# A change to a kernel

A Trainium2 kernel in raw Bass. Each change is traced through the code before it is run; then its result is given, and at the end why.

## The inputs

From the reference program:

~~~python
D_MODEL = 1024
BATCH = 1
SEQ = 256
DEPTH = 2
N_Q_HEADS = 8
N_KV_HEADS = 2
HEAD_DIM = 64
Q_GROUP = N_Q_HEADS // N_KV_HEADS
WINDOW = 128
BLOCK = 128
ROPE_THETA = 500000.0
ROT_DIM = HEAD_DIM // 4
ATTN_WIDTH = N_Q_HEADS * HEAD_DIM
KV_WIDTH = N_KV_HEADS * HEAD_DIM
NEG_INF = -1e30
CONV_WIDTH = D_MODEL // 2
CONV_K = 3
SSM_WIDTH = D_MODEL // 2
SSM_GROUP = 16
SSM_GROUPS = SSM_WIDTH // SSM_GROUP
SSM_STATE = 64
DT_MIN = 1e-3
DT_MAX = 1e-1
N_BRANCH = 3
GATE_WIDTH = N_BRANCH * D_MODEL
FFN_HIDDEN = -(-8 * D_MODEL // (3 * 256)) * 256
NORM_EPS = 1e-6
IN_SIZES = (ATTN_WIDTH, KV_WIDTH, KV_WIDTH, CONV_WIDTH, CONV_WIDTH, CONV_WIDTH, SSM_WIDTH, GATE_WIDTH)
IN_COLS = sum(IN_SIZES)
IN_SPLITS = tuple(int(v) for v in np.cumsum(IN_SIZES)[:-1])
EPS = 1e-6
CHUNK = 128
RET_HEADS = 4
RET_DK = 256
RET_DV = 512
RET_QK = RET_HEADS * RET_DK
RET_V = RET_HEADS * RET_DV
ROPE_BASE = 10000.0
SSD_INNER = 2 * D_MODEL
SSD_HEADDIM = 64
SSD_GROUPS = 4
SSD_STATE = 128
def setup_inputs(seed=0):
    out = dict(first_inputs(seed))
    for name, value in second_inputs(seed + 1).items():
        if name != "x":
            out[name + "_2"] = value
    return out
def setup_inputs(seed=0):
    import zlib
    import numpy as np
    out = dict(_drawn_inputs(seed))
    spreads = {}
    factors = {'b_gate': 5.222,
     'attn_sinks': 2.931,
     'ssm_a_re': 8.0,
     'ssm_b_re': 3.067,
     'ssm_b_im': 3.123,
     'ssm_c_re': 3.103,
     'ssm_c_im': 3.126,
     'conv_b_2': 2.879,
     'd_skip_2': 5.741,
     'ssd_norm_w_2': 3.835,
     'norm_ffn_w_2': 2.796,
     'final_norm_w_2': 2.89}
    for name, (base, spread) in spreads.items():
        noise = np.random.default_rng([zlib.crc32(name.encode()), seed]).standard_normal(out[name].shape)
        drawn = base * np.exp(spread * noise) if base else spread * noise
        out[name] = __import__('jax').numpy.asarray(drawn.astype(out[name].dtype))
    for name, factor in factors.items():
        out[name] = (out[name] * factor).astype(out[name].dtype)
    return out
~~~

## The kernel

This version passes the check below. Parts that the changes do not touch are left out, as marked.

~~~python
from contextlib import ExitStack
import concourse.bass as bass
from concourse import mybir
ALU = mybir.AluOpType
ACT = mybir.ActivationFunctionType
AX_X = mybir.AxisListType.X
F32 = mybir.dt.float32
F32R = mybir.dt.float32r
BF16 = mybir.dt.bfloat16
P = 128
T = 256
D = 1024
KD = D // P
DEPTH = 2
EPS = 1e-6
SLAB = 1024
RING = 4
AHEAD = 3
FF = 22
# ... lines 20 to 27 left out
PAIRS = 16
PC = 32
# ... lines 30 to 47 left out
for _name, _n in (("g_mix", KD), ("g_ffn", KD), ("b_gate", 24), ("conv_w", 3 * N1), ("d", N1),
                  ("sink", HEADS), ("a_re", PAIRS), ("a_im", PAIRS), ("log_dt", PAIRS),
                  ("b_re", PAIRS * PC), ("b_im", PAIRS * PC), ("c_re", PAIRS * PC), ("c_im", PAIRS * PC)):
# ... lines 51 to 147 left out
        23: (("scores", 0), ("scores", 1), ("mask", 0), ("scores", 2), ("mask", 1), ("mask", 2)),
        24: (("turn",),),
        25: (("scores", 3), ("mask", 3)),
        26: (("scores", 4), ("scores", 5)),
        27: (("mask", 4),),
        28: (("out_power", 0), ("scores", 6)),
        29: (("mask", 5), ("mask", 6)),
        30: (("scores", 7), ("out_power", 1), ("mask", 7)),
        31: (("maxima",),),
        32: (("out_power", 2), ("out_power", 3)),
        35: (("softmax",), ("normalize",), ("cx",), ("ssm_y",)),
        36: (("pt", 0), ("pt", 1), ("pt_copy", 0), ("pt_copy", 1)),
        37: (("pv", 0), ("pv", 1), ("pv_copy", 0)),
        38: (("pt", 2), ("pt", 3), ("pt_copy", 2), ("pt_copy", 3), ("pv", 2), ("pv", 3), ("pv_lo", 0), ("pv_lo", 1)),
        39: (("pv_copy", 1), ("pt", 4), ("pt", 5), ("pt_copy", 4), ("pt_copy", 5)),
        40: (("pv", 4), ("pv", 5), ("pv_copy", 2), ("pt", 6), ("pt", 7), ("pt_copy", 6), ("pt_copy", 7)),
        41: (("gelu",), ("gelu_lo",), ("pv_lo", 2)),
        43: (("pv_lo", 3),),
        44: (("pv", 6), ("pv", 7), ("pv_copy", 3)),
    },
)
def tasks1(n):
    return [t for i in range(FI0) for t in (("slab", i),) + ORDER1[n].get(i, ())]
def tasks2():
    after = {0: ("mean",), 1: ("roots",), 2: ("tok",), 3: ("h", 0), 4: ("h", 1), 5: ("h", 2), 6: ("h", 3), 7: ("lows",),
             8: ("plain",), 9: ("moved",), 10: ("dt",), 11: ("dt_copy",), 12: ("dt_rows",), 13: ("softplus",)}
    out = []
    for i in range(X20):
        out.append(("slab", i))
        if i in after:
            out.append(after[i])
        if i == 4:
            out.append(("values", 0))
        if i == 13:
            out.append(("dt_act",))
    ret = {}
    for h in range(RH):
        for n, step in ((1, "ret_s"), (3, "ret_y"), (4, "ret_a"), (6, "ret_m")):
            ret[6 * h + n] = (step, h)
    for n in range(XB):
        out.append(("slab", X20 + n))
        if n in ret:
            out.append(ret[n])
        if n == 19:
            out.append(("ret_rs", 0, 3))
    for b in range(NI):
        out.append(("slab", GR20 + b))
        if b == 0:
            out.append(ret[XB])
        if b == 2:
            out.append(("ret_rs", 3, 4))
        if b == 3:
            out.append(("dt_sums",))
        if b % 2:
            out.append(("xdt", b // 2))
    after = {}
    for b in range(NI):
        i = RO_S + 3 * (b // 2) + b % 2
        after.setdefault(i, []).extend([("sums", b)] if b % 2 == 0 else [])
        after.setdefault(i + 1, []).extend([("sums", b + 1)] if b % 2 == 0 else [])
        after.setdefault(i, []).append(("pair", b))
        after.setdefault(i + 1 + b % 2, []).extend([("pair_y", b), ("z_mul", b)])
        after.setdefault(i + 2 + b % 2, []).append(("z_sq", b))
        if b % 4 == 3:
            after.setdefault(i + 3, []).append(("z_a", b // 4))
            after.setdefault(i + (6 if b < NI - 1 else 5), []).append(("z_m", b // 4))
            after.setdefault(i + (7 if b < NI - 1 else 6), []).append(("z_rs", b // 4))
    for g in range(SG):
        after.setdefault(Z20 + 3 + 3 * g, []).append(("cb", g))
    for j, i in enumerate(Z_SLOTS):
        after.setdefault(i, []).append(("z_norm", j))
    for j, i in reversed(list(enumerate(Z_SLOTS))):
        after.setdefault(i + 1, []).insert(0, ("z_cast", j))
    after.setdefault(Z_SLOTS[-1] + 1, []).append(("z_low", NI - 1))
    for i in range(Z20, FI_S2):
        out += [("slab", i)] + after.get(i, [])
    return out
P_N = max(P1_N, P2_N)
P_FIRST = 2 * KD
C1_FIRST = C1["rope_c"][0]
# ... lines 228 to 245 stand in the diff
        work_at = top[0]
        work = place("work", [P, KD, T])
        norm_at = top[0]
        root = place("root", [P, T])
        rinv = place("rinv", [P, T])
        rtmp = place("rtmp", [P, T])
        zpad_at = top[0]
        zpad = place("zpad", [P, 8 + T])
        sel = place("sel", [P, SH], F32R)
        c1_at = top[0]
        c1 = place("c1", [P, C1_N])
        p_at = top[0]
        p1 = place("p1", [P, P_N])
        fac = place("fac", [P, 2 * STEP, PAIRS])
# ... lines 260 to 273 stand in the diff
        vrow = in_arena("vrow", 33792, [P, 2, P])
        prob = in_arena("prob", 34816, [P, HEADS, TRI])
        zs = in_arena("zs", 47104, [P, 2, PAIRS, CH])
        tm = in_arena("tm", 55296, [P, 2, PAIRS * CH])
        xst = in_arena("xst", 63488, [P, 2, PAIRS, CH])
        cab = in_arena("cab", 71680, [P, 2, PAIRS, PC])
        turn = in_arena("turn", 75776, [P, 2, PAIRS, CH])
        decay = in_arena("decay", 83968, [P, PAIRS, CH])
        probt = in_arena("probt", 88064, [P, 2, TRI])
        vt = in_arena("vt", 88064, [P, T])
        o_hi = in_arena("o_hi", 91136, [P, N1, T], F32R)
        o_lo = in_arena("o_lo", 95232, [P, N1, T], F32R)
        ccx = in_arena("ccx", 99328, [P, 2, T])
        cy = in_arena("cy", 101376, [P, 2, T])
        branch = in_arena("branch", 75776, [P, 2, 2 * T])
        cv_hi = in_arena("cv_hi", 103424, [P, N1, T], F32R)
        cv_lo = in_arena("cv_lo", 107520, [P, N1, T], F32R)
        ysg = in_arena("ysg", 55296, [P, N1, T])
        ys_hi = in_arena("ys_hi", 59392, [P, N1, T], F32R)
        ys_lo = in_arena("ys_lo", 47104, [P, N1, T], F32R)
        glu = in_arena("glu", 51200, [P, 2, 2 * T])
        yv = in_arena("yv", 34816, [P, N1, T])
        yv_hi = in_arena("yv_hi", 38912, [P, N1, T], F32R)
        yv_lo = in_arena("yv_lo", 43008, [P, N1, T], F32R)
        bt = in_arena("bt", 55296, [P, 2, PAIRS, P])
        bs = [in_arena("bs_re", 16384, [P, PAIRS, STEP, PC]), in_arena("bs_im", 91136, [P, PAIRS, STEP, PC])]
# ... lines 300 to 307 stand in the diff
        soft = place("soft", [P, 10, 2, HEADS], at=work_at + 4096)
        qt = in_arena("qt", 0, [P, 2 * RH, T])
        kt = in_arena("kt", 8192, [P, 2 * RH, T])
        vr = in_arena("vr", 16384, [P, 2, NI * P])
        r_hi = in_arena("r_hi", 0, [P, NI, T], F32R)
        r_lo = in_arena("r_lo", 16384, [P, NI, T], F32R)
        sgs = in_arena("sgs", 16384, [P, KD, T])
        m_hi = in_arena("m_hi", 0, [P, KD, T], F32R)
        m_lo = in_arena("m_lo", 8192, [P, KD, T], F32R)
        rp = in_arena("rp", 32768, [P, 2, TRI])
        rdec = in_arena("rdec", 35840, [P, RH, TRI])
        lseg = in_arena("lseg", 41984, [P, 2, TRI])
        xs = in_arena("xs", 45056, [P, NI, T])
        xdt = in_arena("xdt", 61440, [P, 2, NI * P])
        sq2 = in_arena("sq2", 61440, [P, 4, T])
        sqz = in_arena("sqz", 35840, [P, 4, T])
        s_hi = in_arena("s_hi", 61440, [P, NI, T], F32R)
        yr = in_arena("yr", 77824, [P, NI, T])
        s_lo = in_arena("s_lo", 77824, [P, NI, T], F32R)
        zq = in_arena("zq", 32768, [P, T])
        mt = in_arena("mt", 94208, [P, 2, TRI])
        wdt_hi = in_arena("wdt_hi", 94208, [P, KD, SH], F32R)
        wdt_lo = in_arena("wdt_lo", 95232, [P, KD, SH], F32R)
        cv = in_arena("cv", 97280, [P, 2, T])
        sums = in_arena("sums", 97280, [P, TRI], F32R)
        dth = in_arena("dth", 99328, [P, T])
        ms = in_arena("ms", 99328, [P, 4, T])
        rr = in_arena("rr", 103424, [P, 4, T])
        sg = in_arena("sg", 107520, [P, 2, T])
        pr = in_arena("pr", 109568, [P, 2, T])
        dts = place("dts", [P, 12, 2, SH], at=norm_at)
        bc = place("bc", [P, 2, SG, T], at=work_at)
        c2 = place("c2", [P, C2_N], at=c1_at + 4 * C1["rope_c"][0])
        p2 = p1
        cbm = place("cbm", [P, SG, TRI], at=p_at + 4 * P2_N)
        above_at = c1_at + 4 * (C1["rope_c"][0] + C2_N)
        above = place("above", [P, P], BF16, at=above_at)
        unit = place("unit", [P, P], BF16, at=above_at + 2 * P)
        assert P2_N + SG * TRI <= P1_N and C2_N + P <= C1_N - C1["rope_c"][0]
        def par1(name, a=0, b=None):
            lo, hi = P1[name]
            return p1[:, lo + a:hi if b is None else lo + b]
        def par2(name, a=0, b=None):
            lo, hi = P2[name]
            return p2[:, lo + a:hi if b is None else lo + b]
        def con1(name):
            return c1[:, C1[name][0]:C1[name][1]]
        def con2(name):
            return c2[:, C2[name][0]:C2[name][1]]
        acc = [ctx.enter_context(nc.psum_tensor(f"acc{i}", [P, 512], F32)) for i in range(4)]
        mid = [ctx.enter_context(nc.psum_tensor(f"mid{i}", [P, 512], F32)) for i in range(4)]
        def sem(name):
            return ctx.enter_context(nc.semaphore(name))
        landed = [sem(f"landed{i}") for i in range(RING)]
        hi_done = sem("hi_done")
        lo_v = sem("lo_v")
        used = sem("used")
        out = [sem(f"out{i}") for i in range(4)]
        consts = sem("consts")
        tables_in = sem("tables_in")
        gains_in = sem("gains_in")
        x_in = [sem(f"x_in{j}") for j in range(2)]
        start_hi = sem("start_hi")
        start_lo = sem("start_lo")
        v_sum = sem("v_sum")
        sum_ok = sem("sum_ok")
        v_gain2 = sem("v_gain2")
        sqm_ok = sem("sqm_ok")
        v_sumb = sem("v_sumb")
        sumb_ok = sem("sumb_ok")
        meanb_ok = sem("meanb_ok")
        v_m2 = sem("v_m2")
        logb_ok = sem("logb_ok")
        rootb_ok = sem("rootb_ok")
        v_normb = sem("v_normb")
        pe_tok = sem("pe_tok")
        a_tok = sem("a_tok")
        consts2 = sem("consts2")
        decays = sem("decays")
        params = sem("params")
# ... lines 388 to 486 left out
        class Layer:
            def __init__(self, second, n):
# ... lines 489 to 493 left out
                self.ffn = n * FF + (DEPTH * FF if second else 0)
        def wait_used(eng, at, i):
            eng.wait_ge(used, at.slab + (i + 1 + RING))
# ... lines 497 to 510 left out
        def _(sp):
# ... lines 512 to 518 left out
            for slot in range(2, RING):
# ... lines 520 to 522 left out
            with sp.Fori(1, TOTAL // RING + 1) as it:
                for slot in range(RING):
                    sp.wait_ge(lo_v, it * RING + (slot + 1 - RING))
                    load(it * RING + slot, slot)
# ... lines 527 to 531 left out
            for slot in range(RING):
                sp.wait_ge(landed[slot], 16 * (TOTAL // RING + 1))
# ... lines 534 to 537 left out
        def _(pe):
# ... lines 539 to 549 left out
            def products(at, i, dst, col, width, ks, hi, lo, first=True, last=True, need=None):
                slot = i % RING
                for j, k in enumerate(ks):
# ... lines 553 to 555 left out
                    wh, wl = w_hi[:, slot, a:a + P], w_lo[:, slot, a:a + P]
# ... lines 557 to 560 left out
            def slab_normed(at, i, t):
                weights_of(at, i)
                bank(at, t)
                slot, dst = i % RING, acc[t % 4][:, 0:T]
                for k in range(KD):
                    a = slice(k * P, k * P + P)
                    pe.wait_ge(hhi_ok, at.split * 4 + (k // 2 + 1))
                    mm(dst, w_hi[:, slot, a], h_hi[:, k, :], start=k == 0, stop=False)
                    mm(dst, w_lo[:, slot, a], h_hi[:, k, :], start=False, stop=False)
                for k in range(KD):
                    pe.wait_ge(h_ok, at.split * 4 + (k // 2 + 1))
                    last = mm(dst, w_hi[:, slot, k * P:k * P + P], h_lo[:, k, :], start=False, stop=k == KD - 1)
                last.then_inc(used, 1)
            def slab_raw(at, i, t, ready_hi, ready_lo):
                weights_of(at, i)
                bank(at, t)
                slot, dst = i % RING, acc[t % 4][:, 0:T]
                for k in range(KD):
                    a = slice(k * P, k * P + P)
                    pe.wait_ge(ready_hi, at.split * KD + (k + 1))
                    mm(dst, w_hi[:, slot, a], g_hi[:, k, :], start=k == 0, stop=False)
                    mm(dst, w_lo[:, slot, a], g_hi[:, k, :], start=False, stop=False)
                for k in range(KD):
                    pe.wait_ge(ready_lo, at.split * KD + (k + 1))
                    last = mm(dst, w_hi[:, slot, k * P:k * P + P], g_lo[:, k, :], start=False, stop=k == KD - 1)
# ... lines 586 to 590 left out
            def part_k4(at, i, t, ks, hi, lo, need=None):
                slot = i % RING
                for k in ks:
                    if need is not None:
                        need(k)
                    for b in range(2):
                        dst = acc[t % 4][:, b * T:(b + 1) * T]
                        a = k * 2 * P + b * P
                        wh, wl = w_hi[:, slot, a:a + P], w_lo[:, slot, a:a + P]
# ... lines 600 to 607 left out
            def mixed_slabs(at, i):
                for ks in ((0, 1, 2, 3), (4, 5), (6, 7)):
                    for n in range(3):
# ... lines 611 to 613 left out
                        slot, dst = (i + n) % RING, acc[(i + n) % 4][:, 0:T]
                        for k in ks:
                            pe.wait_ge(v_mlo, at.n * 4 + (k // 2 + 1))
                            wh, wl = w_hi[:, slot, k * P:(k + 1) * P], w_lo[:, slot, k * P:(k + 1) * P]
# ... lines 618 to 628 left out
            def slab_rows(at, i):
                c, j = divmod(i - V20, 4)
                weights_of(at, i)
                for r in range(2):
# ... lines 633 to 636 left out
                    for b in range(2):
                        k = 2 * j + b
                        wh = w_hi[:, i % RING, b * VCOLS:(b + 1) * VCOLS]
                        wl = w_lo[:, i % RING, b * VCOLS:(b + 1) * VCOLS]
# ... lines 641 to 643 left out
                        hh, hl = g_hi[:, k, r * P:(r + 1) * P], g_lo[:, k, r * P:(r + 1) * P]
# ... lines 645 to 648 left out
            def ffn(at, second):
                si, ti, so, to = ffn_layout(second)
                slab_raw(at, si, ti, gain_hi, gain_lo)
                for j in range(1, 4):
                    slab_k8(at, si + j, ti + j, None, g_hi, g_lo)
                    if j == 1:
                        mean(at, 1)
                with pe.Fori(1, FF // 2) as it:
                    now = Later(at, it, 4, 4)
                    for j in range(4):
                        slab_k8(now, si + j, ti + j, None, g_hi, g_lo)
                def act_ready(k):
                    pe.wait_ge(ff_lo, at.ffn + (k + 1))
                for n in range(KD):
                    slabs_long(at, so + 3 * n, to + n, 3, FF, f_hi, f_lo, act_ready if n == 0 else None)
# ... lines 664 to 679 left out
            def s5_lag(at):
# ... lines 681 to 683 left out
                for pair in range(PAIRS):
                    for i in range(STEP):
                        dst = mid[0][PC * i:PC * i + PC, pair * PC:(pair + 1) * PC]
                        mm(dst, bs[0][:, pair, i, :], cab[:, 0, pair, :], start=True, stop=False, tile_position=(0, PC * i))
                        last = mm(dst, bs[1][:, pair, i, :], cab[:, 1, pair, :], start=False, stop=True,
                                  tile_position=(0, PC * i))
                last.then_inc(pe_lag, 1)
            def s5_in(at, j):
# ... lines 692 to 697 left out
                for part in range(2):
                    for blk in range(N1):
                        cols = slice((part * N1 + blk) * CH, (part * N1 + blk + 1) * CH)
                        for c in range(4):
                            rows = slice(PC * c, PC * c + PC)
                            last = mm(mid[q][rows, cols], bt[:, part, 4 * blk + q, rows], u4[:, blk, q, :], start=True, stop=True,
                                      tile_position=(0, PC * c))
                last.then_inc(pe_bu, 1)
            def s5_out(at):
# ... lines 707 to 710 left out
                for blk in range(N1):
                    for j in range(STEP):
                        for q in range(4):
                            pair = blk * 4 + q
                            at_col = (blk % 2) * T + j * CH
                            dst = mid[2 + blk // 2][PC * q:PC * q + PC, at_col:at_col + CH]
                            mm(dst, lag[:, pair, j, :], u4[:, blk, q, :], start=True, stop=False, tile_position=(0, PC * q))
                            mm(dst, ce[0][:, pair, j, :], xst[:, 0, pair, :], start=False, stop=False, tile_position=(0, PC * q))
                            last = mm(dst, ce[1][:, pair, j, :], xst[:, 1, pair, :], start=False, stop=True,
                                      tile_position=(0, PC * q))
# ... lines 721 to 768 left out
            def first_slab(at, i):
                if i == 0:
                    slab_raw(at, i, i, start_hi, start_lo)
                elif i < K0:
                    slab_k8(at, i, i, None, g_hi, g_lo)
# ... lines 774 to 796 left out
            pe.sem_inc(used, RING)
# ... lines 798 to 1009 left out
        def _(act):
            def split(at, i):
                slot = i % RING
                act.wait_ge(landed[slot], (at.slab // RING + (i // RING + 1)) * 16)
                act.wait_ge(used, at.slab + (i + 1))
                nc.scalar.copy(w_hi[:, slot, :], w_raw[:, slot, :]).then_inc(hi_done, 1)
# ... lines 1016 to 1021 left out
            def gained(at, second, b):
                gain = (par2 if second else par1)("g_ffn", b, b + 1)
                wait_x(act, at, second, 1, b)
                nc.scalar.activation(g_hi[:, b, :], x[:, b, :], ACT.Identity, scale=gain).then_inc(gain_hi, 1)
# ... lines 1026 to 1045 left out
            def raw(gain, b):
                nc.scalar.activation(g_hi[:, b, :], x[:, b, :], ACT.Identity, scale=gain[:, b:b + 1]).then_inc(start_hi, 1)
# ... lines 1048 to 1055 left out
            def ffn(at, second):
# ... lines 1057 to 1064 left out
                def pair(now, first):
                    for b in range(2):
# ... lines 1067 to 1069 left out
                        nc.scalar.activation(f_act[:, b, :], f_act[:, b, :], ACT.Silu).then_inc(out[(ti + 2 * b) % 4], 1)
# ... lines 1071 to 1077 left out
                with act.Fori(1, FF // 2) as it:
# ... lines 1079 to 1104 left out
            def spread(at, q):
# ... lines 1106 to 1108 left out
                for j in range(STEP):
                    last = nc.scalar.copy(u4[PC * j:PC * j + PC, :, q, :], u[PC * q:PC * q + PC, :, j, :])
# ... lines 1111 to 1115 left out
            def lag_copy(at, j):
                act.wait_ge(v_lag, at.n + 1)
                for i in range(j + 1):
                    row = STEP - 1 - (j - i)
                    last = nc.scalar.copy(lag[PC * i:PC * i + PC, :, j, :],
                                          mid[0][PC * row:PC * row + PC, :].rearrange("p (a c) -> p a c", a=PAIRS))
# ... lines 1122 to 1374 left out
        def _(dve):
# ... lines 1376 to 1385 left out
            def split(at, i):
                slot = i % RING
                dve.wait_ge(hi_done, at.slab + (i + 1))
                tt(w_lo[:, slot, :], w_raw[:, slot, :], w_hi[:, slot, :].bitcast(F32), SUB).then_inc(lo_v, 1)
            def gained(at, second, b):
# ... lines 1391 to 1393 left out
                stt(g_lo[:, b, :], x[:, b, :], gain, g_hi[:, b, :].bitcast(F32), MUL, SUB).then_inc(gain_lo, 1)
# ... lines 1395 to 1411 left out
            def raw(split_n, gain, b):
                dve.wait_ge(start_hi, split_n * KD + (b + 1))
                stt(g_lo[:, b, :], x[:, b, :], gain[:, b:b + 1], g_hi[:, b, :].bitcast(F32), MUL, SUB).then_inc(start_lo, 1)
# ... lines 1415 to 1461 left out
            def ffn(at, second, own=None):
# ... lines 1463 to 1468 left out
                def pair(now, first):
                    for b in range(2):
# ... lines 1471 to 1475 left out
                        tt(f_act[:, b, :], acc[(t - 1) % 4][:, 0:T], rinv[:, :], MUL).then_inc(v_gate, 1)
# ... lines 1477 to 1480 left out
                        tt(f_prod[:, b, :], f_act[:, b, :], acc[t % 4][:, 0:T], MUL).then_inc(out[t % 4], 1)
                        wait_out(dve, now, t)
                        tt(f_prod[:, b, :], f_prod[:, b, :], rinv[:, :], MUL).then_inc(v_prod, 1)
# ... lines 1484 to 1486 left out
                        copy(f_hi[:, k, :], f_prod[:, b:b + 1, :]).then_inc(ff_hi, 1)
                        dve.wait_ge(ff_hi, now.ffn + (b + 1))
                        tt(f_lo[:, k, :], f_prod[:, b:b + 1, :], f_hi[:, k, :].bitcast(F32), SUB).then_inc(ff_lo, 1)
                pair(at, True)
                with dve.Fori(1, FF // 2) as it:
# ... lines 1492 to 1531 left out
            def prep_c(at, own):
# ... lines 1533 to 1592 left out
                f_re = tiny[:, 24, :].unsqueeze(2).to_broadcast([P, PAIRS, PC])
                f_im = tiny[:, 25, :].unsqueeze(2).to_broadcast([P, PAIRS, PC])
                t0 = ptmp[:, 0, 0:PAIRS * PC].rearrange("p (a c) -> p a c", a=PAIRS)
                t1 = ptmp[:, 1, 0:PAIRS * PC].rearrange("p (a c) -> p a c", a=PAIRS)
# ... lines 1597 to 1603 left out
            def double(at, own, k):
# ... lines 1605 to 1610 left out
                t0 = ptmp[:, 0, 0:PAIRS * n].rearrange("p (a c) -> p a c", a=PAIRS)
                t1 = ptmp[:, 1, 0:PAIRS * n].rearrange("p (a c) -> p a c", a=PAIRS)
# ... lines 1613 to 1620 left out
            def power(at, own, p):
# ... lines 1622 to 1624 left out
                l_re, l_im = (fac[:, 2 * (p - 1) + part, :].unsqueeze(2).to_broadcast([P, PAIRS, PC]) for part in range(2))
                b_re, b_im = (par1(name).rearrange("p (a c) -> p a c", a=PAIRS) for name in ("b_re", "b_im"))
                t0, t1 = (ptmp[:, part, :].rearrange("p (a c) -> p a c", a=PAIRS) for part in range(2))
# ... lines 1628 to 1638 left out
            def out_power(at, own, j):
                l_re, l_im = (fac[:, 2 * j + part, :].unsqueeze(2).to_broadcast([P, PAIRS, PC]) for part in range(2))
                c_re, c_im = cab[:, 0, :, :], cab[:, 1, :, :]
                t0, t1 = (tm[:, part, 0:PAIRS * PC].rearrange("p (a c) -> p a c", a=PAIRS) for part in range(2))
# ... lines 1643 to 2130 left out
def kernel(x, norm_mix, w_in, b_gate, attn_sinks, w_attn_o, conv_w, w_conv_o, ssm_a_re, ssm_a_im, ssm_b_re, ssm_b_im,
# ... lines 2132 to 2139 left out
    def blocks(w, width=P):
        k, n = w.shape
# ... lines 2142 to 2146 left out
    def slabs8(w):
        return blocks(w).reshape(-1, P, SLAB)
    def slabs4(w):
        return blocks(w, 2 * P).reshape(-1, P, SLAB)
    def row_slabs(w):
        k, n = w.shape
        return w.reshape(k // (2 * P), 2, P, n // VCOLS, VCOLS).transpose(3, 0, 2, 1, 4)
    def long_slabs(w):
        b = blocks(w)
        n, _, k, _ = b.shape
        m = -(-k // KD)
        full = np.zeros((n, P, m * KD, P), f32)
        full[:, :, :k] = b
        return full.reshape(n, P, m, SLAB).transpose(0, 2, 1, 3)
    head_order = np.arange(HEADS).reshape(2, HEADS // 2).T.reshape(-1)
    by_head = (head_order[:, None] * HD + np.arange(HD)).reshape(-1)
    stream = np.zeros((TOTAL + RING, P, SLAB), f32)
    p_d = np.zeros((2 * DEPTH, P, P_N), f32)
    at = 0
    def push(part):
        nonlocal at
        part = part.reshape(-1, P, SLAB)
        stream[at:at + len(part)] = part
        at += len(part)
    def interleave(*parts):
        parts = [p.reshape(p.shape[0], -1, P, SLAB) for p in parts]
        return np.concatenate(parts, axis=1)
    for n in range(DEPTH):
# ... lines 2175 to 2187 left out
        push(interleave(slabs8(fi[:, :FF * P]), slabs8(fi[:, FF * P:])))
# ... lines 2189 to 2203 left out
        for name, b in (("b_re", ssm_b_re), ("b_im", ssm_b_im)):
            b = arr(b)[n].reshape(PAIRS, 2, 64, 16)
            full = np.zeros((2, 64, PAIRS, 2, 16), f32)
            for a in range(2):
                full[a, :, :, a, :] = b[:, a].transpose(1, 0, 2)
            put(name, full.reshape(P, PAIRS * PC))
        for name, c in (("c_re", ssm_c_re), ("c_im", ssm_c_im)):
            c = arr(c)[n].reshape(PAIRS, 2, 16, 64)
            full = np.zeros((2, 64, PAIRS, 2, 16), f32)
            for a in range(2):
                full[a, :, :, a, :] = c[:, a].transpose(2, 0, 1)
            put(name, full.reshape(P, PAIRS * PC))
    for n in range(DEPTH):
# ... lines 2217 to 2229 left out
        push(interleave(slabs8(gu[:, :FF * P]), slabs8(gu[:, FF * P:])))
# ... lines 2231 to 2254 left out
    pos = np.arange(T, dtype=f32)
    half = ROT // 2
    inv = (f32(500000.0) ** (-np.arange(0, ROT, 2, dtype=f32) / f32(ROT))).astype(f32)
# ... lines 2258 to 2272 left out
    inv = (f32(10000.0) ** (-np.arange(P, dtype=f32) / f32(P))).astype(f32)
# ... lines 2274 to 2285 left out
    args = [nc.dram_tensor(name, a.shape, mybir.dt.from_np(a.dtype), kind="ExternalInput").ap() for name, a in ins.items()]
# ... lines 2287 to 2290 left out
~~~

## The check

Each version is built for the chip and then run in the instruction-level simulator with its race detector on. The run must end, and the outputs must be finite and agree with the reference within bounds. A version can fail by a data race, a semaphore race, a deadlock, NaN or inf, wrong values, a read of memory that it has not written, or a refusal by the build. The simulator fills memory that was never written with NaN and refuses most reads of bytes that still belong to an earlier tile.

## Change 1, to the kernel above

~~~diff
--- before.py
+++ after.py
@@ -228,18 +228,21 @@
 def hybrid_kernel(nc, weights, x_t, p_d, c1_d, c2_d, decay_d, out_t):
     with ExitStack() as ctx:
         top = [16512]
-        def place(name, shape, dtype=F32, at=None):
+        def place(name, shape, dtype=F32, at=None, pad=0):
+            full = list(shape)
+            full[-1] += pad
             n = 4
-            for v in shape[1:]:
+            for v in full[1:]:
                 n *= v
             if at is None:
                 at = top[0]
                 top[0] += -(-n // 32) * 32
             assert at + n <= nc.sbuf_usable_end, (name, at + n)
-            return nc.alloc_sbuf_tensor_at(name, shape, dtype, offset=at)
+            t = nc.alloc_sbuf_tensor_at(name, full, dtype, offset=at)
+            return t[:, :, 0:shape[-1]] if pad else t
         w_raw = place("w_raw", [P, RING, SLAB])
-        w_hi = place("w_hi", [P, RING, SLAB], F32R)
-        w_lo = place("w_lo", [P, RING, SLAB], F32R)
+        w_hi = place("w_hi", [P, RING, SLAB], F32R, pad=4)
+        w_lo = place("w_lo", [P, RING, SLAB], F32R, pad=4)
         x = place("x", [P, KD, T])
         h_hi = place("h_hi", [P, KD, T], F32R)
         h_lo = place("h_lo", [P, KD, T], F32R)
@@ -260,14 +263,14 @@
         gain2 = place("gain2", [P, KD])
         rtok = place("rtok", [P, 2])
         arena = top[0]
-        def in_arena(name, at, shape, dtype=F32):
-            return place(name, shape, dtype, arena + at)
-        f_hi = in_arena("f_hi", 0, [P, FF, T], F32R)
-        f_lo = in_arena("f_lo", 22528, [P, FF, T], F32R)
-        f_act = in_arena("f_act", 45056, [P, 2, T])
-        f_prod = in_arena("f_prod", 47104, [P, 2, T])
-        g_hi = in_arena("g_hi", 51200, [P, KD, T], F32R)
-        g_lo = in_arena("g_lo", 59392, [P, KD, T], F32R)
+        def in_arena(name, at, shape, dtype=F32, pad=0):
+            return place(name, shape, dtype, arena + at, pad)
+        f_hi = in_arena("f_hi", 0, [P, FF, T], F32R, pad=6)
+        f_lo = in_arena("f_lo", 23072, [P, FF, T], F32R, pad=6)
+        f_act = in_arena("f_act", 46144, [P, 2, T])
+        f_prod = in_arena("f_prod", 48192, [P, 2, T])
+        g_hi = in_arena("g_hi", 52288, [P, KD, T], F32R, pad=4)
+        g_lo = in_arena("g_lo", 60608, [P, KD, T], F32R, pad=4)
         gate = in_arena("gate", 0, [P, 24, T])
         u = in_arena("u", 24576, [P, N1, STEP, CH])
         qk = in_arena("qk", 28672, [P, 5, T])
@@ -300,8 +303,8 @@
         lag = in_arena("lag", 91136, [P, PAIRS, STEP, PC])
         ce = [in_arena("ce_re", 47104, [P, PAIRS, STEP, PC]), in_arena("ce_im", 75776, [P, PAIRS, STEP, PC])]
         u4 = place("u4", [P, N1, 4, CH], at=work_at)
-        ptmp = in_arena("ptmp", 45056, [P, 2, PAIRS * PC])
-        tiny = in_arena("tiny", 49152, [P, 32, PAIRS])
+        ptmp = in_arena("ptmp", 46144, [P, 2, PAIRS * PC])
+        tiny = in_arena("tiny", 50240, [P, 32, PAIRS])
         sqm = in_arena("sqm", 88064, [P, KD, T])
         r1 = in_arena("r1", 96256, [P, T])
         m2 = in_arena("m2", 97280, [P, T])
~~~

### Trace

1. The hunks in order.
 - `place` gains `pad`. It allocates a last dimension of `shape[-1] + pad` and returns `t[:, :, 0:shape[-1]]`.
 - `w_hi` and `w_lo` get `pad=4`, so the row pitch goes from 1024 to 1028 words.
 - `f_hi` and `f_lo` get `pad=6` (pitch 262) and `f_lo` moves from 22528 to 23072. `f_act` moves to 46144 and `f_prod` to 48192.
 - `g_hi` moves to 52288 and `g_lo` to 60608, both with `pad=4` (pitch 260).
 - `ptmp` moves from 45056 to 46144, `tiny` from 49152 to 50240.
 - No semaphore, PSUM bank, loop or instruction changes.

2. Arithmetic of the moved group, as arena offsets per partition.
 - `f_hi`: 22·262·4 = 23056, so [0, 23056). Next start 23072.
 - `f_lo`: [23072, 46128). Next start 46144.
 - `f_act`: 2·256·4 = 2048, so [46144, 48192). `f_prod`: [48192, 50240).
 - `ptmp`: 2·16·32·4 = 4096, so [46144, 50240). `tiny`: 32·16·4 = 2048, so [50240, 52288).
 - `g_hi`: 8·260·4 = 8320, so [52288, 60608). `g_lo`: [60608, 68928).

 Each start is at or after the previous end. The old layout had `ptmp` exactly over `f_act` plus `f_prod`, and `tiny` exactly between `f_prod` and `g_hi`. The new one has the same relation, so aliasing inside this group is unchanged.

3. Space. `w_hi` takes 4·1028·4 = 16448 bytes where it took 16384, so the two weight buffers add 128 bytes and the arena base rises by 128. Does the arena itself grow? Its top is `cv_lo` at 107520 + 4096 = 111616, and `pr` at 109568 + 2048 = 111616. The moved group ends at 68928, so the top does not move. `C1_N` and `nc.sbuf_usable_end` are not printed, so the total cannot be formed; the growth is 128 bytes.

4. Is the returned view legal in every printed use? Every padded buffer has three dimensions, so `t[:, :, 0:shape[-1]]` fits. `w_hi[:, slot, a:a + P]` has a largest `a` of 7·128 = 896 and an end of 1024, inside the view. `w_hi[:, slot, :]` is 1024 words, matching `w_raw[:, slot, :]`. `f_hi[:, k, :]` with one block is 256 words at pitch 262, matching `f_prod[:, b:b + 1, :]`. A register-held `k` multiplies a pitch of 1048 bytes, a multiple of 4. `.bitcast(F32)` keeps 4-byte elements. Partitions still come from dim 0 with one row step, which is what the Trainium skill's SBUF page demands. No printed line flattens the last two dimensions of a padded buffer. The view closes for the printed uses.

5. Are pad words ever read? Block 7 of `g_lo` is words 7·260 = 1820 to 2075; the slice ends at 2076, before the four pad words. For `f_hi`, k = 0, 11 and 21 start at 0, 11528 and 22008 bytes and each spans 1024; the 24 pad bytes after each lie outside the slice. The NaN fill of the pads is not reached.

6. Which neighbours does `f_lo` newly touch? The new bytes are [45056, 46128). `f_lo[21]` holds data in 45080 to 46104. In the first kind of layer `prob` spans [34816, 47104) if `TRI` is 384, and it already overlapped `f_lo`. In the second kind `xs` starts at 45056 and formerly met only `f_act`. Could `xs[0]` be written while the previous FFN's last matmuls read `f_lo[21]`? `xs` comes from the slabs at `X20` onward (`("slab", X20 + n)`), which TensorE issues after the FFN's. The skill has matmuls complete in program order, so a result from those slabs implies the FFN reads are over. This closes. In the other direction, `f_lo[20]` and `f_lo[21]` are written only after the last FFN slabs, beyond every use of `xs`.

7. `ptmp` against a draining FFN. Preparation for a next layer may run while TensorE still reads `f_lo`. The new `ptmp` starts at 46144 and `f_lo` ends at 46128, so no new overlap. `tiny` meets no f or g buffer.

8. `ptmp` and `tiny` against the S5 buffers. `prob` head 7 is [45568, 47104): the old `ptmp` overlapped it too, and the new one touches less of `prob`. `ce_re` and `zs`, both [47104, 55296), overlapped old `ptmp` part 1 and all of old `tiny`. New `tiny` additionally meets `zs` part 1, [51200, 55296), by 1088 bytes. Old `tiny` lay wholly in `zs` part 0, [47104, 51200), so its readers already had to precede that writer. The printed `tiny` reads are the coefficients `f_re` and `f_im` in `prep_c`, while `power` and `out_power` take theirs from `fac`. The lines that write `zs` are left out. The phase order is the same, so the extra part is a small residual risk.

9. `g_hi` and `g_lo` against first-phase buffers. `bt` [55296, 71680), `tm` [55296, 63488) and `xst` [63488, 71680) overlapped old g too. The new tail, with data up to 68912, meets `xst` part 1, [67584, 71680), which the old one missed. `xst` is state for `s5_out`, well after the slabs before `K0` that read g, and it is consumed before the layer's FFN. `glu` [51200, 55296) overlapped before and now overlaps less.

10. `gained` at the end of the second kind of layer. `s_hi` is [61440, 77824). Old `g_lo[0]` and `g_lo[1]` ended at 61440 and missed it; `g_lo[2]` began exactly on `s_hi[0]`. New `g_lo[0]` is [60608, 61632), so it meets `s_hi[0]` by 192 bytes. Could `g_lo[0]` be written while TensorE reads `s_hi[0]`? Lines that decide it, `wait_x` and the end-of-layer slabs, are left out. In the old code blocks 2 to 7 already lay on `s_hi[0]` to `s_hi[5]`, so those writes had to be ordered behind the `s_hi` reads. A schedule that freed only blocks 0 and 1 early is not excluded. New `g_lo[6]` and `g_lo[7]` reach `s_hi[5]` to `s_hi[7]`, and whatever covers the whole matmul group covers them.

11. Reads of g in the second kind of layer. `slab_rows` reads `g_hi[:, k, ...]`, and `xs` [45056, 61440) and `xdt` [61440, 77824) overlapped g before as well. `xs` blocks follow slabs later in TensorE order, so a shift of about 1.1 KiB changes only which block is met.

12. Ring traffic. `split` on ScalarE writes `w_hi[:, slot, :]` after `used` reaches `at.slab + (i + 1)`; VectorE writes `w_lo` after `hi_done`. Slots stay disjoint: slot 3 starts at 12336 bytes and its data end at 16432, under 16448. Counts and waits are the same.

13. Weighing. No failure is shown. Each start in the moved group is at or after the previous end, pads are never read, arithmetic and waits are unchanged. The riskiest new access is the write of `g_lo[0]` over the first bytes of `s_hi[0]`. The old overlap of `g_lo[2]` with the same block argues for an order already being there, although the closing line is not printed. After it come the 128 extra bytes of SBUF and an unseen flattening of a padded view. The forecast is a pass, with a race as the main alternative.

Verdict before the run: it passes the check (chance of passing: 80 in 100).

### Result

The version passed the check. It also gave the right result on a Trainium2 chip.

## Why change 1 passed

A near version failed with a data race:

~~~text
RaceCondition: Single-core race (core 0)
WRITE(ptmp_106) without proper synchronization with prior op READ(f_lo_67) which is PE instruction #3430, but this WRITE is only synchronized with PE instructions through #3365.
Prior Instruction I-3134 :  PE Matmult out=[dt.float32@acc2_set:[[512, 128], [1, 256]]] in=[dt.float32r@f_lo_67_set+5502:[[5764, 128], [1, 256]], dt.float32r@w_hi_50_set+640:[[4112, 128], [1, 128]]] start_tensor_calc=False stop_tensor_calc=False tile_size=(128, 128) tile_position=(0, 0) 
[cut]
~~~

From that version to this one:

~~~diff
--- before.py
+++ after.py
@@ -270,6 +270,6 @@
         f_act = in_arena("f_act", 46144, [P, 2, T])
         f_prod = in_arena("f_prod", 48192, [P, 2, T])
-        g_hi = in_arena("g_hi", 51200, [P, KD, T], F32R, pad=4)
-        g_lo = in_arena("g_lo", 59520, [P, KD, T], F32R, pad=4)
+        g_hi = in_arena("g_hi", 52288, [P, KD, T], F32R, pad=4)
+        g_lo = in_arena("g_lo", 60608, [P, KD, T], F32R, pad=4)
         gate = in_arena("gate", 0, [P, 24, T])
         u = in_arena("u", 24576, [P, N1, STEP, CH])
@@ -304,6 +304,6 @@
         ce = [in_arena("ce_re", 47104, [P, PAIRS, STEP, PC]), in_arena("ce_im", 75776, [P, PAIRS, STEP, PC])]
         u4 = place("u4", [P, N1, 4, CH], at=work_at)
-        ptmp = in_arena("ptmp", 45056, [P, 2, PAIRS * PC])
-        tiny = in_arena("tiny", 49152, [P, 32, PAIRS])
+        ptmp = in_arena("ptmp", 46144, [P, 2, PAIRS * PC])
+        tiny = in_arena("tiny", 50240, [P, 32, PAIRS])
         sqm = in_arena("sqm", 88064, [P, KD, T])
         r1 = in_arena("r1", 96256, [P, T])
~~~

The easiest place to break was the end of `f_lo`. `pad=6` gives it 22·262·4 = 23056 bytes from 23072, so it ends at 46128. `ptmp = in_arena("ptmp", 46144, ...)` starts 16 bytes later.

The near version left `ptmp` at 45056, so it covered [45056, 49152). Its message names PE reading `f_lo_67_set+5502`. That is 21·262, block 21, whose data lie at arena bytes 45080 to 46104, wholly inside that `ptmp`. The `ptmp` write was ordered only behind PE instructions through #3365, while the read is #3430.

Nothing makes that preparation write wait for the last FFN reads, and in this version nothing has to, because the ranges are disjoint. In the kernel before the change the protection was the same kind: `f_lo` ended at 22528 + 22528 = 45056, exactly where `ptmp` began.

The rule comes from the message: a write over bytes that another engine still reads needs a wait reaching that read. Moving `ptmp` puts `tiny` at [50240, 52288), which is why `g_hi` starts at 52288.

The trace in hindsight. The forecast was right. Steps 2 and 7 decided it: `f_lo` ends at 46128 and `ptmp` starts at 46144, with the draining FFN named as the hazard.

Step 6 is false in "formerly met only `f_act`": `xs` [45056, 61440) also covered old `f_prod`, `ptmp`, `tiny`, `g_hi` and the first 2048 bytes of `g_lo`. It is also false that `f_lo[20]` and `f_lo[21]` are written only after the last FFN slabs: the first output group in `slabs_long` waits through `act_ready` for `ff_lo`, so they are written before those slabs use them, after the slabs that give their gate and up products.

Steps 8 and 10 rested on left-out lines, the writers of `zs` and the waits before `g_lo[0]`. Step 9 took the timing of `xst` from phase order. The pass shows no race there in this schedule, and settles the unseen flattening of a padded view and the 128 extra bytes.

To carry over. When a buffer in a hand-placed arena is padded, recompute its end and compare it with every alias that starts at its old end, above all scratch written by another engine whose waits do not cover the buffer's last reads.
